# Final RMS norm of the last layer: rsqrt constants folded into the gains, mean square fused into one reduction, and the closing instructions reordered across engines

A Trainium2 kernel in Tile, reviewed for correctness before it was run.

## The reference

~~~python
import jax, jax.numpy as jnp
from jax import lax
import numpy as np
D_MODEL = 1024
BATCH = 1
SEQ = 256
DEPTH = 2
N_HEADS = 8
HEAD_DIM = 64
KV_RANK = 256
IDX_HEADS = 8
IDX_DIM = 64
TOPK_MAX = 256
Q_BLOCK = 128
POOL_WINDOWS = (2, 4, 8, 16)
POOL_WIDTH = 512
POOL_GROUP = POOL_WIDTH // len(POOL_WINDOWS)
SSD_HEADS = 16
SSD_HEAD_DIM = 64
D_INNER = SSD_HEADS * SSD_HEAD_DIM
N_GROUPS = 2
D_STATE = 128
CONV_WIDTH = 4
CONV_DIM = D_INNER + 2 * N_GROUPS * D_STATE
CHUNK = 128
D_FF = 2816
PLE_DIM = 256
N_BRANCHES = 3
EPS = 1e-6
IN_SPLITS = (N_HEADS * HEAD_DIM, KV_RANK, IDX_HEADS * IDX_DIM, IDX_HEADS, IDX_DIM,
             POOL_WIDTH, D_INNER, CONV_DIM, SSD_HEADS, N_BRANCHES * D_MODEL)
IN_COLS = sum(IN_SPLITS)
kernel_name = "hybrid_dsa_pool_ssd_macaron_trunk"
def rmsnorm(x, g):
    x32 = x.astype(jnp.float32)
    y = x32 * lax.rsqrt(jnp.mean(x32 * x32, axis=-1, keepdims=True) + EPS)
    return (y * g.astype(jnp.float32)).astype(x.dtype)
def swiglu(x, w_gate, w_up, w_down):
    return (jax.nn.silu(x @ w_gate) * (x @ w_up)) @ w_down
def dsa_attention(q, c_kv, q_idx, w_idx, k_idx, w_uk, w_uv):
    b, s = q.shape[:2]
    n_blk = s // Q_BLOCK
    k_top = min(TOPK_MAX, s // 4)
    q_lat = jnp.einsum("bshd,rhd->bshr", q, w_uk)
    def to_blocks(a):
        return jnp.moveaxis(a.reshape((b, n_blk, Q_BLOCK) + a.shape[2:]), 1, 0)
    key_pos = jnp.arange(s)
    gather = jax.vmap(lambda c, i: c[i])
    def one_block(args):
        j, ql, qi, wi = args
        q_pos = j * Q_BLOCK + jnp.arange(Q_BLOCK)
        causal = key_pos[None, :] <= q_pos[:, None]
        idx = jnp.einsum("bqh,bqhs->bqs", wi,
                         jax.nn.relu(jnp.einsum("bqhd,bsd->bqhs", qi, k_idx)))
        idx = jnp.where(causal[None], idx.astype(jnp.float32), -jnp.inf)
        _, sel = lax.top_k(idx, k_top)
        valid = sel <= q_pos[None, :, None]
        c_sel = gather(c_kv, sel)
        logits = jnp.einsum("bqhr,bqkr->bqhk", ql, c_sel).astype(jnp.float32) * (HEAD_DIM ** -0.5)
        logits = jnp.where(valid[:, :, None, :], logits, -jnp.inf)
        probs = jax.nn.softmax(logits, axis=-1).astype(c_sel.dtype)
        return jnp.einsum("bqhk,bqkr->bqhr", probs, c_sel)
    o_lat = lax.map(one_block, (jnp.arange(n_blk), to_blocks(q_lat), to_blocks(q_idx), to_blocks(w_idx)))
    o_lat = jnp.moveaxis(o_lat, 0, 1).reshape(b, s, N_HEADS, KV_RANK)
    o = jnp.einsum("bshr,rhd->bshd", o_lat, w_uv)
    return o.reshape(b, s, N_HEADS * HEAD_DIM)
def pool_mixer(xp, w_pool, scale):
    b, s, _ = xp.shape
    x32 = xp.astype(jnp.float32)
    cs = jnp.concatenate([jnp.zeros((b, 1, POOL_WIDTH), jnp.float32), jnp.cumsum(x32, axis=1)], axis=1)
    pos = jnp.arange(s)
    outs = []
    for g, w in enumerate(POOL_WINDOWS):
        sl = slice(g * POOL_GROUP, (g + 1) * POOL_GROUP)
        lo = jnp.maximum(pos + 1 - w, 0)
        win_sum = cs[:, 1:, sl] - cs[:, lo, sl]
        count = jnp.minimum(pos + 1, w).astype(jnp.float32)[None, :, None]
        outs.append(win_sum / count - x32[:, :, sl])
    pooled = jnp.stack(outs, axis=2).astype(xp.dtype)
    mixed = jnp.einsum("bsgc,gcd->bsgd", pooled, w_pool).reshape(b, s, POOL_WIDTH)
    return mixed * scale
def causal_depthwise_conv(x, w, bias):
    k = w.shape[0]
    y = lax.conv_general_dilated(x, w[:, None, :], window_strides=(1,), padding=[(k - 1, 0)],
                                 dimension_numbers=("NWC", "WIO", "NWC"),
                                 feature_group_count=x.shape[-1])
    return y + bias
def segsum(a):
    t = a.shape[-1]
    rep = jnp.broadcast_to(a[..., None], a.shape + (t,))
    rep = jnp.where(jnp.tril(jnp.ones((t, t), bool), -1), rep, 0.0)
    ss = jnp.cumsum(rep, axis=-2)
    return jnp.where(jnp.tril(jnp.ones((t, t), bool), 0), ss, -jnp.inf)
def ssd_chunked(xdt, da, bm, cm):
    b, s, h, p = xdt.shape
    g, n = bm.shape[2], bm.shape[3]
    e = h // g
    c = s // CHUNK
    dt_ = xdt.dtype
    X = xdt.reshape(b, c, CHUNK, g, e, p)
    A = da.reshape(b, c, CHUNK, g, e).transpose(0, 3, 4, 1, 2)
    Bc = bm.reshape(b, c, CHUNK, g, n)
    Cc = cm.reshape(b, c, CHUNK, g, n)
    a_cs = jnp.cumsum(A, axis=-1)
    L = jnp.exp(segsum(A)).astype(dt_)
    cb = jnp.einsum("bclgn,bcsgn->bgcls", Cc, Bc)
    y_diag = jnp.einsum("bgecls,bcsgep->bclgep", cb[:, :, None] * L, X)
    decay_states = jnp.exp(a_cs[..., -1:] - a_cs).astype(dt_)
    states = jnp.einsum("bclgn,bgecl,bclgep->bcgepn", Bc, decay_states, X)
    chunk_decay = jnp.exp(a_cs[..., -1]).astype(dt_)
    def step(carry, inp):
        st, dec = inp
        return carry * dec[..., None, None] + st, carry
    init = jnp.zeros((b, g, e, p, n), dt_)
    _, prev = lax.scan(step, init, (jnp.moveaxis(states, 1, 0), jnp.moveaxis(chunk_decay, 3, 0)))
    prev = jnp.moveaxis(prev, 0, 1)
    y_off = jnp.einsum("bclgn,bcgepn,bgecl->bclgep", Cc, prev, jnp.exp(a_cs).astype(dt_))
    return (y_diag + y_off).reshape(b, s, h, p)
def ssd_mixer(z, xbc, dt_raw, conv_w, conv_b, dt_bias, a_log, d_skip, norm_g):
    b, s, _ = z.shape
    xbc = jax.nn.silu(causal_depthwise_conv(xbc, conv_w, conv_b))
    xs, bm, cm = jnp.split(xbc, [D_INNER, D_INNER + N_GROUPS * D_STATE], axis=-1)
    xs = xs.reshape(b, s, SSD_HEADS, SSD_HEAD_DIM)
    bm = bm.reshape(b, s, N_GROUPS, D_STATE)
    cm = cm.reshape(b, s, N_GROUPS, D_STATE)
    dt = jax.nn.softplus((dt_raw + dt_bias).astype(jnp.float32))
    da = dt * (-jnp.exp(a_log.astype(jnp.float32)))
    y = ssd_chunked(xs * dt[..., None].astype(xs.dtype), da, bm, cm)
    y = y + xs * d_skip[:, None]
    y = y.reshape(b, s, D_INNER) * jax.nn.silu(z)
    return rmsnorm(y, norm_g)
def setup_inputs(seed: int = 0) -> dict:
    key = jax.random.key(seed)
    ks = iter(jax.random.split(key, 40))
    def w(shape, fan_in):
        return jax.random.normal(next(ks), shape, jnp.float32) * (fan_in ** -0.5)
    def gain(shape):
        return 1.0 + 0.02 * jax.random.normal(next(ks), shape, jnp.float32)
    L = DEPTH
    x = jax.random.normal(next(ks), (BATCH, SEQ, D_MODEL), jnp.float32)
    p = jax.random.normal(next(ks), (DEPTH, BATCH, SEQ, PLE_DIM), jnp.float32)
    dt0 = jnp.exp(jax.random.uniform(next(ks), (L, SSD_HEADS), jnp.float32,
                                     jnp.log(1e-3), jnp.log(1e-1)))
    dt_bias = dt0 + jnp.log(-jnp.expm1(-dt0))
    a_log = jnp.log(jax.random.uniform(next(ks), (L, SSD_HEADS), jnp.float32, 1.0, 16.0))
    return {
        "x": x,
        "p": p,
        "ffn1_norm": gain((L, D_MODEL)),
        "ffn1_w_gate": w((L, D_MODEL, D_FF), D_MODEL),
        "ffn1_w_up": w((L, D_MODEL, D_FF), D_MODEL),
        "ffn1_w_down": w((L, D_FF, D_MODEL), D_FF),
        "mix_norm": gain((L, D_MODEL)),
        "w_in": w((L, D_MODEL, IN_COLS), D_MODEL),
        "kv_norm": gain((L, KV_RANK)),
        "idx_k_norm": gain((L, IDX_DIM)),
        "w_uk": w((L, KV_RANK, N_HEADS, HEAD_DIM), KV_RANK),
        "w_uv": w((L, KV_RANK, N_HEADS, HEAD_DIM), KV_RANK),
        "pool_w": w((L, len(POOL_WINDOWS), POOL_GROUP, POOL_GROUP), POOL_GROUP),
        "pool_scale": gain((L, POOL_WIDTH)),
        "conv_w": w((L, CONV_WIDTH, CONV_DIM), CONV_WIDTH),
        "conv_b": 0.01 * jax.random.normal(next(ks), (L, CONV_DIM), jnp.float32),
        "dt_bias": dt_bias,
        "a_log": a_log,
        "d_skip": gain((L, SSD_HEADS)),
        "ssd_norm": gain((L, D_INNER)),
        "w_br_attn": w((L, N_HEADS * HEAD_DIM, D_MODEL), N_HEADS * HEAD_DIM),
        "w_br_pool": w((L, POOL_WIDTH, D_MODEL), POOL_WIDTH),
        "w_br_ssd": w((L, D_INNER, D_MODEL), D_INNER),
        "w_out": w((L, D_MODEL, D_MODEL), D_MODEL),
        "ffn2_norm": gain((L, D_MODEL)),
        "ffn2_w_gate": w((L, D_MODEL, D_FF), D_MODEL),
        "ffn2_w_up": w((L, D_MODEL, D_FF), D_MODEL),
        "ffn2_w_down": w((L, D_FF, D_MODEL), D_FF),
        "ple_norm": gain((L, D_MODEL)),
        "ple_w_gate": w((L, D_MODEL, D_MODEL), D_MODEL),
        "ple_w_proj": w((L, PLE_DIM, D_MODEL), PLE_DIM),
        "final_norm": gain((D_MODEL,)),
    }
def reference(x, p, ffn1_norm, ffn1_w_gate, ffn1_w_up, ffn1_w_down, mix_norm, w_in,
              kv_norm, idx_k_norm, w_uk, w_uv, pool_w, pool_scale, conv_w, conv_b,
              dt_bias, a_log, d_skip, ssd_norm, w_br_attn, w_br_pool, w_br_ssd, w_out,
              ffn2_norm, ffn2_w_gate, ffn2_w_up, ffn2_w_down, ple_norm, ple_w_gate,
              ple_w_proj, final_norm):
    b, s, _ = x.shape
    offs = [int(v) for v in np.cumsum(IN_SPLITS)[:-1]]
    h = x
    for i in range(DEPTH):
        h = h + 0.5 * swiglu(rmsnorm(h, ffn1_norm[i]), ffn1_w_gate[i], ffn1_w_up[i], ffn1_w_down[i])
        u = rmsnorm(h, mix_norm[i])
        (q, c_kv, q_idx, w_idx, k_idx, x_pool, z, xbc, dt_raw, gate_raw) = jnp.split(u @ w_in[i], offs, axis=-1)
        y_attn = dsa_attention(q.reshape(b, s, N_HEADS, HEAD_DIM), rmsnorm(c_kv, kv_norm[i]),
                               q_idx.reshape(b, s, IDX_HEADS, IDX_DIM), w_idx,
                               rmsnorm(k_idx, idx_k_norm[i]), w_uk[i], w_uv[i])
        y_pool = pool_mixer(x_pool, pool_w[i], pool_scale[i])
        y_ssd = ssd_mixer(z, xbc, dt_raw, conv_w[i], conv_b[i], dt_bias[i], a_log[i], d_skip[i], ssd_norm[i])
        g_attn, g_pool, g_ssd = jnp.split(jax.nn.sigmoid(gate_raw), N_BRANCHES, axis=-1)
        merged = (g_attn * (y_attn @ w_br_attn[i]) + g_pool * (y_pool @ w_br_pool[i])
                  + g_ssd * (y_ssd @ w_br_ssd[i]))
        h = h + merged @ w_out[i]
        h = h + 0.5 * swiglu(rmsnorm(h, ffn2_norm[i]), ffn2_w_gate[i], ffn2_w_up[i], ffn2_w_down[i])
        h = h + jax.nn.sigmoid(rmsnorm(h, ple_norm[i]) @ ple_w_gate[i]) * (p[i] @ ple_w_proj[i])
    return rmsnorm(h, final_norm)
_drawn_inputs = setup_inputs
def setup_inputs(seed=0):
    import zlib
    import numpy as np
    out = dict(_drawn_inputs(seed))
    spreads = {}
    factors = {'ffn1_norm': 3.765,
     'kv_norm': 8.0,
     'idx_k_norm': 4.929,
     'pool_scale': 5.308,
     'conv_b': 6.128,
     'd_skip': 5.809,
     'ssd_norm': 4.679,
     'ffn2_norm': 5.803,
     'ple_norm': 8.0,
     'final_norm': 2.888}
    for name, (base, spread) in spreads.items():
        noise = np.random.default_rng([zlib.crc32(name.encode()), seed]).standard_normal(out[name].shape)
        drawn = base * np.exp(spread * noise) if base else spread * noise
        out[name] = __import__('jax').numpy.asarray(drawn.astype(out[name].dtype))
    for name, factor in factors.items():
        out[name] = (out[name] * factor).astype(out[name].dtype)
    return out
~~~

## The kernel before

This version passed the check below.

Parts that the change does not touch are left out, as marked.

~~~python
from contextlib import ExitStack
import numpy as np
import concourse.bass as bass
import concourse.tile as tile
from concourse import bacc, mybir
from concourse.bass_utils import run_bass_kernel_spmd
F = mybir.dt.float32
FR = mybir.dt.float32r
I32 = mybir.dt.int32
AF = mybir.ActivationFunctionType
OP = mybir.AluOpType
AX = mybir.AxisListType
P = 128
D = 1024
S = 256
DEPTH = 2
KD = D // P
FF = 2816
KF = FF // P
EPS = 1e-6
NEG = -3.0e38
UNIT = 1024
BF = 352
LINE = 128
WINDOWS = (2, 4, 8, 16)
POOLPAD = 16
CC = {}
# ... lines 28 to 36 left out
NCC = -(-_n // 32) * 32
GAINS = 64
U_FFN1 = 0
U_BF = U_FFN1 + 2 * KF + KF
U_KV = U_BF + 4
U_IN = U_KV + 2
U_POOL = U_IN + 56
U_LIFT = U_POOL + 1
U_OUT = U_LIFT + 16
U_FFN2 = U_OUT + 8
U_PLEP = U_FFN2 + 3 * KF
U_PLEG = U_PLEP + 2
NU = U_PLEG + 8
T_XBC, T_Z, T_QI, T_Q, T_XP, T_G = 0, 12, 20, 24, 28, 32
class Builder:
    def __init__(self, ctx, tc, ins, out, order=None):
# ... lines 53 to 61 left out
        def pool(name, bufs, **kw):
            return ctx.enter_context(tc.tile_pool(name=name, bufs=bufs, **kw))
# ... lines 64 to 73 left out
    def bank(self, tag="mm"):
        return self.ps.tile([P, 512], F, tag=tag, name=self.name(tag),
                            bufs=4)
    def t(self, shape, dtype=F, tag="t2", bufs=None):
        bufs = {"t2": 6, "t1": 6}.get(tag, 1) if bufs is None else bufs
        where = self.tmp if tag in ("t1", "t2", "rs_r", "acc") else self.small
        return where.tile(shape, dtype, tag=tag, name=self.name(tag), bufs=bufs)
    def a(self, shape, dtype, tag, bufs=1):
        return self.act.tile(shape, dtype, tag=tag, name=self.name(tag), bufs=bufs)
    def mm(self, *args, **kw):
        self.tc.keep_in_program_order(self.nc.tensor.matmul(*args, **kw))
    def transpose(self, *args):
        self.tc.keep_in_program_order(self.nc.tensor.transpose(*args))
    def turn(self, ins):
        self.tc.stamp_issue_order_token(ins.ins, "turn")
    AHEAD = 4
    def unit(self, *key, ahead=AHEAD, keep=False):
        self.used.append(key)
        if self.order is None:
            return self.load(*key)
        i = len(self.used) - 1
        assert self.order[i] == key
        for j in range(len(self.made), min(i + ahead, len(self.order) - 1) + 1):
            self.made.append(self.load(*self.order[j], keep))
        return self.made[i]
    def parts(self):
        raw = self.wp.tile([P, UNIT], F, tag="raw", name=self.name("raw"), bufs=4)
        hi = self.wp.tile([P, UNIT], FR, tag="whi", name=self.name("whi"), bufs=5)
        if self.gap is None:
            self.gap = self.wp.tile([P, LINE // 4], F, name="gap")
        lo = self.wp.tile([P, UNIT], FR, tag="wlo", name=self.name("wlo"), bufs=5)
        return raw, hi, lo
    def load(self, layer, u, n, keep=False):
        nc = self.nc
        raw, hi, lo = self.parts()
        nc.sync.dma_start(raw[:, :n], self.ins["w"][layer, u, :, :n])
        nc.scalar.copy(hi[:, :n], raw[:, :n])
        ins = nc.vector.tensor_tensor(lo[:, :n], raw[:, :n], hi[:, :n].bitcast(F), op=OP.subtract)
        if keep:
            self.tc.keep_in_program_order(ins)
        self.turn(ins)
        return hi, lo
    def head(self):
        nc = self.nc
        keep = self.tc.keep_in_program_order
        first = self.both(F)
        w = first[:, GAINS:].rearrange("p (a b) -> p a b", a=KD)
# ... lines 121 to 130 left out
        for c in range(0, KD, 2):
            s = slice(GAINS + c * 2 * S if c else 0, GAINS + (c + 2) * 2 * S)
            keep(nc.sync.dma_start(first[:, s], self.ins["x"][:, s]))
        warm = self.t([P, 1], tag="warm", bufs=1)
        nc.gpsimd.memset(warm, 0.0)
        keep(nc.scalar.activation(warm, warm, AF.Tanh))
        def chunk(c):
            g = first[:, CC["ffn1_norm"] + c:CC["ffn1_norm"] + c + 1]
            hi, lo, src = self.uh[:, c], self.ul[:, c], self.x[:, c]
            keep(nc.scalar.mul(hi, src, g))
            keep(nc.vector.scalar_tensor_tensor(lo, src, g, hi.bitcast(F),
                                                op0=OP.mult, op1=OP.subtract))
        for c in range(0, KD, 2):
            chunk(c)
            s = slice(c, c + 2)
            keep(nc.scalar.copy(whi[:, s], w[:, s]))
            keep(nc.vector.tensor_tensor(wlo[:, s], w[:, s], whi[:, s].bitcast(F),
                                         op=OP.subtract))
            chunk(c + 1)
        self.fetch(2)
    def fetch(self, n):
        for key in (self.order or ())[len(self.made):n]:
            self.made.append(self.load(*key))
    def both(self, dtype):
        return self.a([P, GAINS + 2 * KD * S], dtype, "a8")
    def two(self, dtype):
        x = self.both(dtype)[:, :2 * KD * S].rearrange("p (a b c) -> p a b c", a=2, b=KD)
        return x[:, 0], x[:, 1]
    def mm3(self, ps, a, b, start, stop, keep=False):
        mm = self.nc.tensor.matmul
        (self.mm if keep else mm)(ps, a[0], b[0], start=start, stop=False)
        mm(ps, a[0], b[1], start=False, stop=False)
        mm(ps, a[1], b[0], start=False, stop=stop)
    def mmk_late(self, ps, w, u, keep, mid, late):
        mm = self.nc.tensor.matmul
        last = KD - 1
        for k in range(KD + late):
            if k == 5 and mid:
                self.later()
            s = slice(k * P, (k + 1) * P)
            if k < KD:
                (self.mm if keep and k == 0 else mm)(ps, w[0][:, s], u[0][:, k],
                                                     start=k == 0, stop=False)
                mm(ps, w[0][:, s], u[1][:, k], start=False, stop=False)
            if k >= late:
                k -= late
                mm(ps, w[1][:, k * P:(k + 1) * P], u[0][:, k], start=False, stop=k == last)
    def mmk(self, outs, u, aside=False, keep=False, mid=False):
        last = KD - 1
        pair = len(outs) > 1
        for ps, w in outs:
            for k in range(last if pair else KD):
                s = slice(k * P, (k + 1) * P)
                if k == 4 and mid:
                    self.later()
                self.mm3(ps, (w[0][:, s], w[1][:, s]), (u[0][:, k], u[1][:, k]),
                         k == 0, k == last, keep=k == 0 and keep)
        if not pair:
            return
        if aside:
            self.later()
        for a, b in ((0, 0), (1, 0), (0, 1)):
            for ps, w in outs:
                mm = self.mm if a + b == 0 and aside else self.nc.tensor.matmul
                mm(ps, w[a][:, last * P:], u[b][:, last], start=False, stop=b == 1)
    def split(self, hi, lo, src):
        self.nc.scalar.copy(hi, src)
        self.nc.vector.tensor_tensor(lo, src, hi.bitcast(F), op=OP.subtract)
    def split_scaled(self, hi, lo, src, scale):
        self.nc.scalar.mul(hi, src, scale)
        self.nc.vector.scalar_tensor_tensor(lo, src, scale, hi.bitcast(F),
                                            op0=OP.mult, op1=OP.subtract)
    def rsqrt(self, y, x, n):
        nc = self.nc
        xh = self.t([P, 8], tag="rs_h", bufs=2)
        t = self.t([P, 8], tag="rs_t", bufs=2)
        self.turn(nc.vector.tensor_scalar(t[:, :n].bitcast(I32), x.bitcast(I32), 1, None,
                                          op0=OP.logical_shift_right))
        self.turn(nc.vector.tensor_scalar(xh[:, :n], x, -0.5, None, op0=OP.mult))
        self.turn(nc.vector.tensor_scalar(y[:, :n].bitcast(I32), t[:, :n].bitcast(I32), -1,
                                          0x5F3759DF, op0=OP.mult, op1=OP.add))
        for _ in range(3):
            if n > 2:
                nc.vector.tensor_tensor(t[:, :n], y[:, :n], xh[:, :n], op=OP.mult)
                nc.vector.tensor_tensor(t[:, :n], t[:, :n], y[:, :n], op=OP.mult)
            else:
                for i in range(n):
                    s = slice(i, i + 1)
                    self.turn(nc.vector.scalar_tensor_tensor(t[:, s], y[:, s], xh[:, s],
                                                             y[:, s], op0=OP.mult, op1=OP.mult))
            self.turn(nc.vector.scalar_tensor_tensor(y[:, :n], t[:, :n], 1.5, y[:, :n],
                                                     op0=OP.add, op1=OP.mult))
    def rsqrt1(self, y, x):
        nc = self.nc
        K = (2 / 3) ** (1 / 7)
        A = -(3 * K / 8) ** 0.5
        xa = self.t([P, 8], tag="rs_h", bufs=2)[:, :1]
        t = self.t([P, 8], tag="rs_t", bufs=2)[:, :1]
        self.turn(nc.vector.tensor_scalar(y.bitcast(I32), x.bitcast(I32), -0.5, float(0x5F3759DF),
                                          op0=OP.mult, op1=OP.add))
        self.turn(nc.vector.tensor_scalar(xa, x, A, None, op0=OP.mult))
        def step(out, a, c, b, op):
            self.turn(nc.vector.scalar_tensor_tensor(out, a, c, b, op0=op, op1=OP.mult))
        step(t, y, xa, y, OP.mult)
        step(t, t, -1.25 * K / A, t, OP.add)
        step(y, t, 1.875 * K, y, OP.add)
        step(t, y, xa, y, OP.mult)
        step(y, t, -3 * A * K * K, y, OP.add)
    def rsqrt_wide(self, y, x, t, n):
        nc = self.nc
        K = (2 / 3) ** (1 / 7)
        A = -(3 * K / 8) ** 0.5
        k = 0x5F3759DF + (n.bit_length() - 1 << 22)
        def step(out, a, c, b, op):
            self.turn(nc.vector.scalar_tensor_tensor(out, a, c, b, op0=op, op1=OP.mult))
        self.turn(nc.vector.tensor_scalar(y.bitcast(I32), x.bitcast(I32), -0.5, float(k),
                                          op0=OP.mult, op1=OP.add))
        step(t, y, A / n, x, OP.mult)
        self.turn(nc.vector.tensor_tensor(t, t, y, op=OP.mult))
        step(t, t, -1.25 * K / A, t, OP.add)
        step(y, t, 1.875 * K, y, OP.add)
        step(t, y, A / n, x, OP.mult)
        self.turn(nc.vector.tensor_tensor(t, t, y, op=OP.mult))
        step(y, t, -3 * A * K * K, y, OP.add)
    def square(self, c, src):
        nc = self.nc
        if c == 0:
            self.acc = self.t([P, S], tag="acc", bufs=2)
            sq = self.acc
        else:
            sq = self.t([P, S], tag="t1")
        nc.scalar.activation(sq, src, AF.Square)
        if c == 0:
            return
        nc.vector.tensor_tensor(self.acc, self.acc, sq, op=OP.add)
    def squares(self):
        nc = self.nc
        self.acc = self.t([P, S], tag="acc", bufs=2)
        for c in range(KD):
            sq = self.t([P, S], tag="t1") if c else self.acc
            self.tc.keep_in_program_order(nc.scalar.activation(sq, self.x[:, c], AF.Square))
            if c:
                self.turn(nc.vector.tensor_tensor(self.acc, self.acc, sq, op=OP.add))
            if c == 3:
                yield
    def rnorm(self, late=False, gap=1, col=False):
        nc = self.nc
        r = self.t([P, S], tag="rs_r", bufs=2)
        rc = self.t([P, 8], tag="rs_y", bufs=2) if col else None
        def steps():
            if late:
                yield from self.squares()
            with self.tc.high_priority(offset=160):
                hi, lo = (self.t([P, S], FR, tag="t1") for _ in range(2))
                self.turn(nc.vector.tensor_copy(hi, self.acc))
                self.turn(nc.vector.scalar_tensor_tensor(lo, self.acc, EPS * D / P, hi.bitcast(F),
                                                         op0=OP.add, op1=OP.subtract))
            for _ in range(gap):
                yield
            ps = self.bank("aux")
            for i, d in enumerate((hi, lo)):
                self.mm(ps[:, :S], self.onesr, d, start=(i == 0), stop=(i == 1))
            with self.tc.high_priority(offset=160):
                w = self.t([P, S], tag="t1")
                self.rsqrt_wide(r, ps[:, :S], w, D)
                for h in range(2 if col else 0):
                    s = slice(h * P, (h + 1) * P)
                    self.turn(nc.vector.tensor_tensor_reduce(w[:, s], r[:, s], self.ident, 1.0, 0.0,
                                                             OP.mult, OP.add,
                                                             accum_out=rc[:, h:h + 1]))
        self.todo = steps()
        if not late:
            self.later()
        return rc, r
    def later(self):
        if self.todo is not None and next(self.todo, self) is self:
            self.todo = None
    def constants(self):
        nc = self.nc
        c = self.const
        self.ident = c.tile([P, P], F, name="ident")
        self.ones = c.tile([P, P], F, name="ones")
        self.tri = c.tile([P, P], F, name="tri")
        self.after = c.tile([P, 4, P], mybir.dt.bfloat16, name="after")
        nc.gpsimd.memset(self.ones, 1.0)
        nc.gpsimd.affine_select(out=self.ident, in_=self.ones, pattern=[[-1, P]],
                                compare_op=OP.is_equal, fill=0.0, base=0, channel_multiplier=1)
        nc.gpsimd.affine_select(out=self.tri, in_=self.ones, pattern=[[1, P]],
                                compare_op=OP.is_ge, fill=0.0, base=0, channel_multiplier=-1)
        for i in range(4):
            nc.gpsimd.affine_select(out=self.after[:, i], in_=self.ones, pattern=[[1, P]],
                                    compare_op=OP.is_gt, fill=0.0, base=0, channel_multiplier=-1)
        self.onesr = c.tile([P, P], FR, name="onesr")
        nc.vector.tensor_copy(self.onesr, self.ones)
        self.cc = [c.tile([P, NCC], F, name=f"cc{i}") for i in range(DEPTH)]
    def col(self, layer, name, i=0, n=1):
        k = CC[name] + i
        return self.cc[layer][:, k:k + n]
    def new_u(self):
        self.uh = self.a([P, KD, S], FR, "uh", 2)
        self.ul = self.a([P, KD, S], FR, "ul", 2)
    def prep(self, c, layer, gain, square=True):
        g = self.col(layer, gain, c)
        self.split_scaled(self.uh[:, c], self.ul[:, c], self.h[:, c], g)
        if square:
            self.square(c, self.h[:, c])
    def u(self, k):
        return self.uh[:, k], self.ul[:, k]
    def add_h(self, c, ps, r=None, scale=1.0, old=None):
        nc = self.nc
        old = (self.h if old is None else old)[:, c]
        if r is None:
            nc.vector.scalar_tensor_tensor(self.h[:, c], ps, scale, old, op0=OP.mult, op1=OP.add)
            return
        t = self.t([P, S], tag="t1")
        nc.vector.tensor_tensor(t, ps, r, op=OP.mult)
        nc.vector.scalar_tensor_tensor(self.h[:, c], t, scale, old, op0=OP.mult, op1=OP.add)
    def ffn(self, layer, u0, nxt, aside=None):
        nc = self.nc
# ... lines 350 to 354 left out
        for f in range(KF):
            if f == 0 and not first:
                ps = [self.bank()[:, :S] for _ in range(2)]
                ahead = 2 if u0 == U_FFN1 else 3
                self.mmk([(ps[j], self.unit(layer, u0 + j, 1024, ahead=ahead, keep=True))
                          for j in range(2)],
                         u, u0 != U_FFN1)
# ... lines 362 to 370 left out
            else:
                ps = self.bank()
                ps = [ps[:, :S], ps[:, S:]]
                for j in range(2):
# ... lines 375 to 379 left out
                    w = self.unit(layer, u0 + n, 1024, ahead=ahead)
                    keep = j == 0 and f in ((2, 3, 4, 5) if first else (1,))
                    mid = u0 == U_FFN1 and n == (4 if first else 2)
                    if first and f < 5:
                        self.mmk_late(ps[j], w, u, keep, mid, (8, 8, 8, 2, 1, 6, 6, 2)[n - 2])
                    else:
                        self.mmk([(ps[j], w)], u, keep=keep, mid=mid)
            if first and f == 2:
                for i, cc in enumerate(self.cc):
                    self.tc.keep_in_program_order(nc.sync.dma_start(cc, self.ins["cc"][i]))
            if aside and f in (2, 6):
                next(aside)
            waiting.append((f, ps))
            if self.todo is None:
                for f1, p1 in waiting:
                    t, th, g = (self.t([P, S], tag="t1") for _ in range(3))
                    with self.tc.high_priority(offset=160):
                        ins = [nc.vector.tensor_tensor(t, p1[0], r, op=OP.mult),
                               nc.vector.tensor_tensor(g, t, p1[1], op=OP.mult)]
                    for x in ins if f1 < (2 if first else 1) else ():
                        self.turn(x)
                    nc.scalar.activation(th, t, AF.Tanh, scale=0.5)
                    nc.vector.scalar_tensor_tensor(g, th, 1.0, g, op0=OP.add, op1=OP.mult)
                    self.split(gh[:, f1], gl[:, f1], g)
                waiting = []
# ... lines 405 to 407 left out
        for c in range(KD):
            ps = self.bank()
            for f in range(KF):
                if n % 8 == 0:
                    w = self.unit(layer, u1 + n // 8, 1024)
                s = slice((n % 8) * P, (n % 8 + 1) * P)
                self.mm3(ps[:, :S], (w[0][:, s], w[1][:, s]), (gh[:, f], gl[:, f]),
                         f == 0, f == KF - 1)
# ... lines 416 to 454 left out
    def mix(self, layer, nxt):
# ... lines 456 to 620 left out
        for c in range(8):
# ... lines 622 to 641 left out
            nc.vector.tensor_tensor(t[:, 0], t[:, 0], t[:, 1], op=OP.add)
            waiting.append((c, t, t2))
            if self.todo is None:
                for c1, t, t2 in waiting:
# ... lines 646 to 804 left out
    def ssd(self, layer, sm, xs, bc, cb, zs, room):
# ... lines 806 to 812 left out
        al = self.t([P, 16], tag="al", bufs=1)
        nc.vector.tensor_tensor(x, sm[:, :, 72:88], self.col(layer, "dt_bias", 0, 16)[:, None, :]
                                .to_broadcast([P, 2, 16]), op=OP.add)
        nc.scalar.activation(y, x, AF.Abs)
        nc.scalar.activation(y, y, AF.Exp, scale=-1.0)
        nc.scalar.activation(al, self.col(layer, "a_log", 0, 16), AF.Exp)
        nc.vector.tensor_scalar(z, y, 2.0, None, op0=OP.add)
        nc.vector.reciprocal(z, z)
        nc.vector.tensor_tensor(y, y, z, op=OP.mult)
        nc.vector.tensor_tensor(s2, y, y, op=OP.mult)
        nc.vector.tensor_scalar(z, s2, 1.0 / 17, None, op0=OP.mult)
        for k in (15, 13, 11, 9, 7, 5, 3):
            nc.vector.scalar_tensor_tensor(z, z, 1.0 / k, s2, op0=OP.add, op1=OP.mult)
        nc.vector.scalar_tensor_tensor(y, z, 1.0, y, op0=OP.add, op1=OP.mult)
        nc.vector.tensor_scalar(x, x, 0.0, None, op0=OP.max)
# ... lines 828 to 833 left out
        dram = self.dram.tile([32, P], F, tag="rates", name=self.name("rates"), bufs=2)
        for i in range(0, P, 32):
            nc.sync.dma_start(dram[:, i:i + 32], rows[i:i + 32])
        e0 = self.t([P, 16], tag="e0", bufs=1)
        yield
        wanted = [(g, h, q) for g in range(2) for h, q in ((0, 0), (0, 1), (1, 0), (1, 1), (1, 2))]
        def fetch(g, h, q):
            i = wanted.index((g, h, q)) % 3 * 2
            x = room[:, i:i + 2].rearrange("p a (b c) -> p (a b) c", b=2)
            if q < 2:
                k = h * 16 + g * 8 + q * 4
                nc.sync.dma_start(x, dram[None, k:k + 4, :].to_broadcast([P, 4, P]))
            else:
                for i in range(2):
                    nc.sync.dma_start(x[i * 64:(i + 1) * 64],
                                      dram[None, 16 + g * 8 + i:16 + g * 8 + 8:2, :]
                                      .to_broadcast([64, 4, P]))
# ... lines 851 to 884 left out
        for k in range(8):
            nc.scalar.mul(y[:, k], xs[:, k], self.col(layer, "d_skip", k))
        for g in range(2):
            gs = slice(g * 4, (g + 1) * 4)
            for h in range(2):
                ms = self.a([P, 2, 4, P], F, "ct")
# ... lines 891 to 918 left out
            nc.vector.tensor_tensor(x0, xt[:, 0, g * 8:(g + 1) * 8],
                                    e0[:, g * 8:(g + 1) * 8, None].to_broadcast([P, 8, 64]),
                                    op=OP.mult)
            po = self.bank("aux")
            e1 = self.t([P, 4, P])
            x = rate(g, 1, 2)
# ... lines 925 to 929 left out
            for j in range(4):
                a = x0[:, 2 * j:2 * j + 2].rearrange("p a b -> p (a b)")
                self.mm(po[:, j * P:(j + 1) * P], a, cb[:, 2, g], start=True, stop=True)
            yield
            nc.vector.tensor_tensor(e1, po.rearrange("p (a b) -> p a b", a=4), e1, op=OP.mult)
            yk = y[:, gs, P:]
            nc.vector.tensor_tensor(yk, yk, e1, op=OP.add)
            yield
            if g == 0:
                ysh, ysl = [], []
            ysh.append(self.a([P, 4, S], FR, "a4", 7))
            ysl.append(self.a([P, 4, S], FR, "a4", 7))
            for i in range(4):
                k = g * 4 + i
                nc.vector.tensor_tensor(y[:, k], y[:, k], zs[:, k], op=OP.mult)
                self.square(k, y[:, k])
                self.split_scaled(ysh[g][:, i], ysl[g][:, i], y[:, k],
                                  self.col(layer, "ssd_norm", k))
                yield
        _, rs = self.rnorm(gap=2)
        return ysh, ysl, rs
    def pool_group(self, layer, g, x, wpl, yp):
# ... lines 952 to 957 left out
            nc.vector.tensor_copy(n[:, :have], cur[:, :have])
            nc.vector.tensor_tensor(n[:, have:], cur[:, have:], cur[:, :pad + S - have], op=OP.add)
            cur, have = n, 2 * have
        yield
        nc.vector.tensor_tensor(cur[:, pad:pad + 16], cur[:, pad:pad + 16],
                                self.col(layer, "pool_corr", g * 16, 16), op=OP.mult)
        y = self.t([P, S], tag="t1")
        nc.vector.scalar_tensor_tensor(y, cur[:, pad:], 1.0 / w, x[:, pad:],
                                       op0=OP.mult, op1=OP.subtract)
        yh = self.t([P, S], FR, tag="t1")
        yl = self.t([P, S], FR, tag="t1")
        with self.tc.high_priority(offset=160):
            self.split(yh, yl, y)
        yield
        yield
        po = self.bank()
        s = slice(g * P, (g + 1) * P)
        self.mm3(po[:, :S], (wpl[0][:, s], wpl[1][:, s]), (yh, yl), True, True)
        self.split_scaled(yp[:, 0, g], yp[:, 1, g], po[:, :S], self.col(layer, "pool_scale", g))
    def ple(self, layer, nxt):
        nc = self.nc
        rc, r = self.rnorm(gap=1, col=not nxt)
        uh, ul = self.uh, self.ul
        ph, pl = self.p
        wp = [self.unit(layer, U_PLEP + i, 1024) for i in range(2)]
        chunks = 8 if nxt else 6
        emb, hg = self.two(F)
        for c in range(0, chunks, 2):
            ps = self.bank("aux")
            for j in range(2):
                w = wp[c // 4]
                for k in range(2):
                    s = slice(((c + j) % 4 * 2 + k) * P, ((c + j) % 4 * 2 + k + 1) * P)
                    self.mm3(ps[:, j * S:(j + 1) * S], (w[0][:, s], w[1][:, s]),
                             (ph[:, k], pl[:, k]), k == 0, k == 1)
            if c > 2:
                self.later()
            nc.scalar.mul(emb[:, c:c + 2], ps.rearrange("p (a b) -> p a b", a=2), 0.5)
        if nxt:
            self.new_u()
        else:
            last = self.last_columns(wp[1])
        def add(c, t):
            nc.vector.scalar_tensor_tensor(t, t, 1.0, emb[:, c], op0=OP.add, op1=OP.mult)
            nc.vector.tensor_tensor(self.h[:, c], self.h[:, c], t, op=OP.add)
            if nxt:
                self.prep(c, *nxt)
                return
            self.square(c, self.h[:, c])
            self.nc.scalar.mul(hg[:, c], self.h[:, c], self.col(0, "final_norm", c))
        before = None
        for c in range(chunks):
            ps = self.bank()
            w = self.unit(layer, U_PLEG + c, 1024, ahead=3 if c == 7 else self.AHEAD)
            for k in range(8):
                s = slice(k * P, (k + 1) * P)
                self.mm3(ps[:, :S], (w[0][:, s], w[1][:, s]), (uh[:, k], ul[:, k]),
                         k == 0, k == 7)
            self.later()
            if c == 7:
                add(*before)
            t = self.t([P, S], tag="t1")
            nc.vector.tensor_tensor(t, ps[:, :S], r, op=OP.mult)
            nc.scalar.activation(t, t, AF.Tanh, scale=0.5)
            if 0 < c < 7:
                add(*before)
            before = c, t
        if nxt:
            add(*before)
            return
        self.finish(layer, rc, hg, last, lambda: add(*before))
    def last_columns(self, wp):
        nc = self.nc
        ph, pl = self.p
        room = self.a([P, KF, S], F, "gh")
        gain = self.a([P, S], F, "idxw", 2)
        nc.sync.dma_start(gain, self.ins["gn"])
        emb, ht = room[:, 0:2], room[:, 2:4]
        ps = self.bank("aux")
        for h in range(2):
            for k in range(2):
                w = [x[:, P * 4:].rearrange("p (c k n) -> p c k n", c=2, k=2)[:, :, k] for x in wp]
                ts = slice(h * P, (h + 1) * P)
                self.mm3(ps[:, h * S:(h + 1) * S].rearrange("p (c n) -> p c n", c=2),
                         (ph[:, k, ts], pl[:, k, ts]), w, k == 0, k == 1)
        self.later()
        nc.scalar.mul(emb, ps.rearrange("p (a b) -> p a b", a=2), 0.5)
        ps = self.bank("aux")
        for h in range(2):
            for c in range(2):
                self.transpose(ps[:, h * S + c * P:h * S + (c + 1) * P],
                               self.h[:, 6 + c, h * P:(h + 1) * P], self.ident)
        nc.scalar.copy(ht, ps.rearrange("p (a b) -> p a b", a=2))
        return room, emb, ht, gain
    def finish(self, layer, rc, hg, last, add):
        nc = self.nc
        uh, ul = self.uh, self.ul
        room, emb, ht, gain = last
        w = [self.unit(layer, U_PLEG + 6 + i, 1024) for i in range(2)]
        half = self.t([P, 8], tag="rs_y", bufs=2)
        keep = self.tc.keep_in_program_order
        keep(nc.vector.tensor_scalar(half[:, :2], rc[:, :2], 0.5, None, op0=OP.mult))
        po = [self.bank(t) for t in ("aux", "aux", "aux", "mm")]
        sums = self.bank("aux")
        v = self.t([P, 2], tag="rs_v", bufs=2)
        s2 = self.t([P, 2], tag="rs_v", bufs=2)
        o = self.a([P, 2, D], F, "uh", 2)
        def head(h):
            ts = slice(h * P, (h + 1) * P)
            self.mm(sums[:, h:h + 1], self.acc[:, ts], self.ones[:, :1], start=True, stop=True)
            nc.vector.tensor_scalar(v[:, h:h + 1], sums[:, h:h + 1], 1.0 / D, EPS, op0=OP.mult,
                                    op1=OP.add)
        def turn(h):
            for c in range(6):
                to = po[h][:, c * P:(c + 1) * P] if c < 4 else \
                    po[2 + h][:, (c - 4) * P:(c - 3) * P]
                self.transpose(to, hg[:, c, h * P:(h + 1) * P], self.ident)
        for h in range(2):
            ts = slice(h * P, (h + 1) * P)
            ps = self.bank()
            for k in range(8):
                if h == 1 and k == 3:
                    head(0)
                x, s = w[k // 4], slice(k % 4 * S, (k % 4 + 1) * S)
                self.mm3(ps[:, :S], (uh[:, k, ts], ul[:, k, ts]), (x[0][:, s], x[1][:, s]),
                         k == 0, k == 7, keep=k == 3 and h == 1)
            if h == 0:
                add()
            else:
                head(1)
            with self.tc.high_priority(offset=160):
                th, hn, g = room[:, 4 + h], room[:, 6 + h], room[:, 8 + h]
                nc.scalar.activation(th, ps[:, :S], AF.Tanh, scale=half[:, h:h + 1])
                nc.vector.scalar_tensor_tensor(th, th, 1.0, emb[:, h], op0=OP.add, op1=OP.mult)
                nc.vector.tensor_tensor(hn, th, ht[:, h], op=OP.add)
                nc.scalar.activation(th, hn, AF.Square, scale=1.0 / 32, accum_out=s2[:, h:h + 1])
                nc.vector.tensor_tensor(g, hn, gain, op=OP.mult)
        for h in range(2):
            turn(h)
            y = self.t([P, 8], tag="rs_y", bufs=2)
            nc.vector.tensor_tensor(v[:, h:h + 1], v[:, h:h + 1], s2[:, h:h + 1], op=OP.add)
            self.rsqrt1(y[:, :1], v[:, h:h + 1])
            q = y[:, :1]
            a, b = o[:, h, :512], o[:, h, 512:]
            for d, src in ((a, po[h]), (b[:, :S], po[2 + h][:, :S]),
                           (b[:, S:], room[:, 8 + h])):
                if h == 0 or d is a:
                    keep(nc.scalar.mul(d, src, q))
                else:
                    nc.vector.tensor_scalar(d, src, q, None, op0=OP.mult)
            nc.sync.dma_start(self.out[h, :, :512], a)
            (nc.scalar if h else nc.sync).dma_start(self.out[h, :, 512:], b)
    def build(self):
        nc = self.nc
        self.constants()
        self.h = self.const.tile([P, KD, S], F, name="h")
        self.a([P, LINE // 8], F, "shift")
        self.new_u()
        self.head()
        for i in range(DEPTH):
            self.ffn(i, U_FFN1, (i, "mix_norm"))
            self.mix(i, (i, "ffn2_norm"))
            self.ffn(i, U_FFN2, (i, "ple_norm"), self.per_layer(i))
            self.ple(i, (i + 1, "ffn1_norm") if i + 1 < DEPTH else None)
def _rows(w):
    k, c = w.shape
    return w.reshape(k // P, P, c // P, P).transpose(2, 1, 0, 3).reshape(c // P, P, k)
def _units(blocks):
    n, _, k = blocks.shape
    flat = blocks.transpose(1, 0, 2).reshape(P, n * k // 1024, 1024)
    return flat.transpose(1, 0, 2)
def _wide(w):
    return w.reshape(2, 4, P, 256).transpose(0, 2, 1, 3).reshape(2, P, UNIT)
def _pad(blocks):
    out = np.zeros((blocks.shape[0], P, UNIT), blocks.dtype)
    out[:, :, :blocks.shape[2]] = blocks
    return out
def _layer_weights(a, i):
    def ffn(pre):
        g, u = _rows(a[pre + "_w_gate"][i]), _rows(a[pre + "_w_up"][i])
        return [np.stack([g, u], 1).reshape(2 * KF, P, D), _units(_rows(a[pre + "_w_down"][i]))]
    w = a["w_in"][i]
    q, ckv, qi, wi, ki, xp, z, xbc, dt, gates = np.split(
        w, np.cumsum([512, 256, 512, 8, 64, 512, 1024, 1536, 16])[:9], axis=1)
    small = np.zeros((P, KD, BF), np.float32)
    small[:, :, :344] = np.concatenate([ckv, wi, ki, dt], 1).reshape(KD, P, 344).transpose(1, 0, 2)
    small = small.reshape(P, KD * BF)
    def kv(m):
        return m.reshape(2, P, 512).transpose(1, 0, 2).reshape(1, P, 1024)
    gate = _rows(a["ple_w_gate"][i])
    cols = np.concatenate([xbc[:, 1024:], xbc[:, :1024], z, qi, q, xp, gates], 1)
    lift = np.stack([np.concatenate([_rows(a["w_br_attn"][i]), _rows(a["w_br_pool"][i])], 2),
                     _rows(a["w_br_ssd"][i])], 1).reshape(16, P, 1024)
    parts = [
# ... lines 1152 to 1165 left out
def _layer_channels(a, i):
# ... lines 1167 to 1170 left out
    cols = {
        "conv_w": a["conv_w"][i].reshape(4, 12, P).transpose(2, 1, 0).reshape(P, 48),
        "d_skip": _channels(np.repeat(a["d_skip"][i], 64)),
        "idx_k_norm": np.tile(a["idx_k_norm"][i], 2)[:, None],
        "dt_bias": np.broadcast_to(a["dt_bias"][i], (P, 16)),
        "a_log": np.broadcast_to(a["a_log"][i], (P, 16)),
        "final_norm": _channels(a["final_norm"]),
        "pool_corr": np.broadcast_to(corr.reshape(64), (P, 64)),
    }
    out = np.concatenate([cols[n] if n in cols else _channels(a[n][i]) for n in CC], 1)
    return np.pad(out, ((0, 0), (0, NCC - out.shape[1])))
def layout(inputs):
# ... lines 1183 to 1187 left out
    return {
        "x": np.ascontiguousarray(np.concatenate([cc[0, :, :GAINS], x], 1)),
        "p": np.ascontiguousarray(a["p"].reshape(DEPTH, S, 2, P).transpose(0, 3, 2, 1)),
        "gn": np.ascontiguousarray(np.broadcast_to(a["final_norm"][768:], (P, 256))),
        "w": np.stack([_layer_weights(a, i) for i in range(DEPTH)]),
        "cc": cc,
    }
def program(arrays):
    order = None
    for last in (False, True):
        nc = bacc.Bacc("TRN2", target_bir_lowering=False, num_devices=1,
                       dynamic_dma_scratch_size=1024)
        ins = {k: nc.dram_tensor(f"in_{k}_dram", v.shape, F, kind="ExternalInput").ap()
               for k, v in arrays.items()}
        out = nc.dram_tensor("out_0_dram", (2, P, D), F, kind="ExternalOutput").ap()
        with tile.TileContext(nc, schedule_with_timeline_sim=True) as tc, ExitStack() as ctx:
            b = Builder(ctx, tc, ins, out, order)
            b.build()
# ... lines 1206 to 1214 left out
~~~

## The change

The change shortens the tail after the last projection. `rsqrt1` leaves out its normalising constants and returns a fixed multiple of the reciprocal root; the inverse factor `RSQRT1` is multiplied beforehand into `fn` and `gain`, off the critical path. Each row half's mean square is finished by one `tensor_tensor_reduce` that starts from the other columns' sum, so half 0's norm can run under half 1's matmuls. The gain product moves to GpSimd, the tail is pinned in program order, and the last stores are split.

~~~diff
--- before.py
+++ after.py
@@ -219,24 +219,22 @@
                     self.turn(nc.vector.scalar_tensor_tensor(t[:, s], y[:, s], xh[:, s],
                                                              y[:, s], op0=OP.mult, op1=OP.mult))
             self.turn(nc.vector.scalar_tensor_tensor(y[:, :n], t[:, :n], 1.5, y[:, :n],
                                                      op0=OP.add, op1=OP.mult))
+    RSQRT1 = -27 / 1024
     def rsqrt1(self, y, x):
         nc = self.nc
-        K = (2 / 3) ** (1 / 7)
-        A = -(3 * K / 8) ** 0.5
-        xa = self.t([P, 8], tag="rs_h", bufs=2)[:, :1]
+        keep = self.tc.keep_in_program_order
         t = self.t([P, 8], tag="rs_t", bufs=2)[:, :1]
-        self.turn(nc.vector.tensor_scalar(y.bitcast(I32), x.bitcast(I32), -0.5, float(0x5F3759DF),
-                                          op0=OP.mult, op1=OP.add))
-        self.turn(nc.vector.tensor_scalar(xa, x, A, None, op0=OP.mult))
+        keep(nc.vector.tensor_scalar(y.bitcast(I32), x.bitcast(I32), -0.5, float(0x5F3759DF),
+                                     op0=OP.mult, op1=OP.add))
         def step(out, a, c, b, op):
-            self.turn(nc.vector.scalar_tensor_tensor(out, a, c, b, op0=op, op1=OP.mult))
-        step(t, y, xa, y, OP.mult)
-        step(t, t, -1.25 * K / A, t, OP.add)
-        step(y, t, 1.875 * K, y, OP.add)
-        step(t, y, xa, y, OP.mult)
-        step(y, t, -3 * A * K * K, y, OP.add)
+            keep(nc.vector.scalar_tensor_tensor(out, a, c, b, op0=op, op1=OP.mult))
+        step(t, y, x, y, OP.mult)
+        step(t, t, -10 / 3, t, OP.add)
+        step(y, t, 5.0, y, OP.add)
+        step(t, y, x, y, OP.mult)
+        step(y, t, -64 / 3, y, OP.add)
     def rsqrt_wide(self, y, x, t, n):
         nc = self.nc
         K = (2 / 3) ** (1 / 7)
         A = -(3 * K / 8) ** 0.5
@@ -996,16 +994,18 @@
         if nxt:
             self.new_u()
         else:
             last = self.last_columns(wp[1])
+            fn = self.t([P, 8], tag="fn", bufs=1)
+            nc.scalar.mul(fn, self.col(0, "final_norm", 0, 8), self.RSQRT1)
         def add(c, t):
             nc.vector.scalar_tensor_tensor(t, t, 1.0, emb[:, c], op0=OP.add, op1=OP.mult)
             nc.vector.tensor_tensor(self.h[:, c], self.h[:, c], t, op=OP.add)
             if nxt:
                 self.prep(c, *nxt)
                 return
             self.square(c, self.h[:, c])
-            self.nc.scalar.mul(hg[:, c], self.h[:, c], self.col(0, "final_norm", c))
+            self.nc.scalar.mul(hg[:, c], self.h[:, c], fn[:, c:c + 1])
         before = None
         for c in range(chunks):
             ps = self.bank()
             w = self.unit(layer, U_PLEG + c, 1024, ahead=3 if c == 7 else self.AHEAD)
@@ -1031,8 +1031,9 @@
         ph, pl = self.p
         room = self.a([P, KF, S], F, "gh")
         gain = self.a([P, S], F, "idxw", 2)
         nc.sync.dma_start(gain, self.ins["gn"])
+        nc.gpsimd.tensor_scalar(gain, gain, self.RSQRT1, None, op0=OP.mult)
         emb, ht = room[:, 0:2], room[:, 2:4]
         ps = self.bank("aux")
         for h in range(2):
             for k in range(2):
@@ -1058,16 +1059,23 @@
         keep = self.tc.keep_in_program_order
         keep(nc.vector.tensor_scalar(half[:, :2], rc[:, :2], 0.5, None, op0=OP.mult))
         po = [self.bank(t) for t in ("aux", "aux", "aux", "mm")]
         sums = self.bank("aux")
-        v = self.t([P, 2], tag="rs_v", bufs=2)
-        s2 = self.t([P, 2], tag="rs_v", bufs=2)
+        v = self.t([P, 4], tag="rs_v", bufs=1)
+        q = []
         o = self.a([P, 2, D], F, "uh", 2)
         def head(h):
             ts = slice(h * P, (h + 1) * P)
             self.mm(sums[:, h:h + 1], self.acc[:, ts], self.ones[:, :1], start=True, stop=True)
-            nc.vector.tensor_scalar(v[:, h:h + 1], sums[:, h:h + 1], 1.0 / D, EPS, op0=OP.mult,
-                                    op1=OP.add)
+            keep(nc.vector.tensor_scalar(v[:, h:h + 1], sums[:, h:h + 1], 1.0 / D, EPS,
+                                         op0=OP.mult, op1=OP.add))
+        def norm(h):
+            th, hn = room[:, 4 + h], room[:, 6 + h]
+            y = self.t([P, 8], tag="rs_h", bufs=2)
+            q.append(y[:, :1])
+            keep(nc.vector.tensor_tensor_reduce(th, hn, hn, 1.0 / D, v[:, h:h + 1], OP.mult, OP.add,
+                                                accum_out=v[:, 2 + h:3 + h]))
+            self.rsqrt1(q[h], v[:, 2 + h:3 + h])
         def turn(h):
             for c in range(6):
                 to = po[h][:, c * P:(c + 1) * P] if c < 4 else \
                     po[2 + h][:, (c - 4) * P:(c - 3) * P]
@@ -1077,37 +1085,36 @@
             ps = self.bank()
             for k in range(8):
                 if h == 1 and k == 3:
                     head(0)
+                    norm(0)
                 x, s = w[k // 4], slice(k % 4 * S, (k % 4 + 1) * S)
                 self.mm3(ps[:, :S], (uh[:, k, ts], ul[:, k, ts]), (x[0][:, s], x[1][:, s]),
                          k == 0, k == 7, keep=k == 3 and h == 1)
             if h == 0:
                 add()
-            else:
+            th, hn, g = room[:, 4 + h], room[:, 6 + h], room[:, 8 + h]
+            keep(nc.scalar.activation(th, ps[:, :S], AF.Tanh, scale=half[:, h:h + 1]))
+            if h == 1:
                 head(1)
-            with self.tc.high_priority(offset=160):
-                th, hn, g = room[:, 4 + h], room[:, 6 + h], room[:, 8 + h]
-                nc.scalar.activation(th, ps[:, :S], AF.Tanh, scale=half[:, h:h + 1])
-                nc.vector.scalar_tensor_tensor(th, th, 1.0, emb[:, h], op0=OP.add, op1=OP.mult)
-                nc.vector.tensor_tensor(hn, th, ht[:, h], op=OP.add)
-                nc.scalar.activation(th, hn, AF.Square, scale=1.0 / 32, accum_out=s2[:, h:h + 1])
-                nc.vector.tensor_tensor(g, hn, gain, op=OP.mult)
+            keep(nc.vector.scalar_tensor_tensor(th, th, 1.0, emb[:, h], op0=OP.add, op1=OP.mult))
+            keep(nc.vector.tensor_tensor(hn, th, ht[:, h], op=OP.add))
+            keep(nc.gpsimd.tensor_tensor(g, hn, gain, op=OP.mult))
+        norm(1)
         for h in range(2):
             turn(h)
-            y = self.t([P, 8], tag="rs_y", bufs=2)
-            nc.vector.tensor_tensor(v[:, h:h + 1], v[:, h:h + 1], s2[:, h:h + 1], op=OP.add)
-            self.rsqrt1(y[:, :1], v[:, h:h + 1])
-            q = y[:, :1]
+        for h in range(2):
             a, b = o[:, h, :512], o[:, h, 512:]
-            for d, src in ((a, po[h]), (b[:, :S], po[2 + h][:, :S]),
-                           (b[:, S:], room[:, 8 + h])):
-                if h == 0 or d is a:
-                    keep(nc.scalar.mul(d, src, q))
+            keep(nc.scalar.mul(a, po[h], q[h]))
+            (nc.scalar if h else nc.sync).dma_start(self.out[h, :, :512], a)
+            for s, src in ((slice(S, 2 * S), room[:, 8 + h]), (slice(0, S), po[2 + h][:, :S])):
+                if h == 0:
+                    keep(nc.scalar.mul(b[:, s], src, q[h]))
                 else:
-                    nc.vector.tensor_scalar(d, src, q, None, op0=OP.mult)
-            nc.sync.dma_start(self.out[h, :, :512], a)
-            (nc.scalar if h else nc.sync).dma_start(self.out[h, :, 512:], b)
+                    keep(nc.vector.tensor_scalar(b[:, s], src, q[h], None, op0=OP.mult))
+                    nc.sync.dma_start(self.out[h, :, 512 + s.start:512 + s.stop], b[:, s])
+            if h == 0:
+                nc.sync.dma_start(self.out[h, :, 512:], b)
     def build(self):
         nc = self.nc
         self.constants()
         self.h = self.const.tile([P, KD, S], F, name="h")
~~~

## The check

The check is the build for the chip, then a run in the instruction-level simulator with its race detector on. The run must end, and the outputs must be finite and agree with the reference within bounds. The ways it can end:

A. it passes
B. a data race: two accesses to the same memory (SBUF, PSUM or DRAM) that nothing orders, a PSUM bank conflict among them
C. a semaphore race: a wait that different increments can meet, or an increment or clear that is not ordered with a wait and can change what the wait sees
D. deadlock or hang: instructions wait on each other for ever, whether the build finds the cycle, the simulator stops, or the run times out
E. NaN or inf turns up in an output or on the way
F. wrong values: finite, but they differ from the reference by more than the check allows
G. a read of memory that was never written or still holds another tile's data, or an access out of bounds
H. the build refuses the kernel: no space, an operand or instruction that the hardware rules do not allow, or a check of the builder such as low-precision accumulation
I. the chip stops the program with an error

## The review, before the run

**Scale of the new `rsqrt1`.** Let u = x·y0².
- The first three steps give t = u, then t = u² − (10/3)u, then y1 = y0(5 − (10/3)u + u²). This is 8/3 of the quintic step y0(15/8 − 10u/8 + 3u²/8).
- Then t = (64/9)û, and y = (64/9)(û − 3)·(8/3)ŷ = (512/27)(û − 3)ŷ.
- Newton's step is −½(û − 3)ŷ, so y = −(1024/27)·rsqrt(x). `RSQRT1 = -27 / 1024` is exactly the inverse.

Columns 0–5 get the factor once, through `fn` in `hg`. Columns 6–7 get it once, through `gain` into `g`. Both are then multiplied by `q[h]`, so the signs cancel. Magnitudes stay near 38 times the root, which is harmless in fp32. The only visible caller of `rsqrt1` is `finish`. The other visible norm goes through `rsqrt_wide`, which is unchanged.

**Mean square.** `head` writes `v[:, h]` = sums/D + EPS over six chunks. `norm` adds Σ hn²/D over the last 256 columns, with `v[:, h:h+1]` as the start value. The old form was Square with scale 1/32, plus an add; 1/32² = 1/1024, so they agree. EPS enters once.

This is the least trusted place. The only other visible use of `tensor_tensor_reduce` passes the float `0.0` in that position. An AP there must be accepted, and must mean an initial value rather than a term added per element. A per-partition [P, 1] fp32 scalar is an ordinary Vector operand, and the 1.0, 0.0, mult, add call fits scale and initial value.

**Order of reads and writes.**
- `norm(h)` overwrites `th` only after `hn` has been formed from it, and nothing reads `th` afterwards.
- GpSimd reads `hn` while Vector reads it too, which is read against read. `g` has its own slice, `room[:, 8 + h]`, and `room` has 22 slices.
- `gain` is loaded by DMA, scaled in place on GpSimd and read by GpSimd. Tile orders all three, and every operand is in SBUF.
- `v` columns 0–1 and 2–3 are separate, and each is written before it is read.
- `head(0)` comes after `add()`, so `self.acc` holds all six squares and `hg[:, 5]` is written before the transposes.

**PSUM.** `po[0]`, `po[1]`, `po[2]` and `sums` fill the four "aux" buffers. The two `ps` tiles and `po[3]` use three of the four "mm" buffers. `sums` receives two single-matmul groups in different columns, as before. A start clears only written-bits, not data, as the PSUM page of the Trainium skill says, so column 0 survives the second start. Both `turn` calls now precede the reads, and no bank is reused between them.

**Slots.**
- "rs_h" holds `q[0]` and `q[1]` in two buffers, with no later claimant. "rs_t" also has two for two uses.
- "rs_y" holds only `rc` and `half`.
- "rs_v" becomes one tile, and no visible code asks for a second. A hidden use with `bufs=2` would be a build risk.
- `fn` adds 32 bytes per partition, while "rs_v" gives up a buffer.

**Scheduling.** The `keep` calls follow program order, which respects every dependency. No kept instruction waits for a slot released by a later one. `q[0]` needs only the `sums` matmul, `add()` and `hn`, all earlier.

**Indices.** `col(0, "final_norm", 0, 8)` covers eight columns. Half 0 stores `:512` and `512:`. Half 1 stores `:512`, `768:1024` and `512:768`. The regions are disjoint and complete, and each source matches its columns. `fn` is read only on the path with no `nxt`, where it is defined.

**Builder.** GpSimd `tensor_scalar` and `tensor_tensor` run on fp32 SBUF tiles starting at partition 0. Vector instructions have at most one PSUM input.

Chances: A 84%, B 1%, C 0.5%, D 3%, E 0.5%, F 4%, G 1%, H 5.5%, I 0.5%.
Forecast: A

## The result

The version passed the check. It also gave the right result on a Trainium2 chip.

## Why

**The scaled root and its inverse.** Write u = x·y0², where y0 is the guess from the bit pattern.
- `step(t, t, -10 / 3, t, OP.add)` and `step(y, t, 5.0, y, OP.add)` give y0(u² − (10/3)u + 5). That is 8/3 of the quintic step, ŷ.
- `step(t, y, x, y, OP.mult)` then holds (64/9)û, with û = x·ŷ².
- `step(y, t, -64 / 3, y, OP.add)` gives (512/27)(û − 3)ŷ. At û = 1 this is −1024/27 times the root.

`RSQRT1 = -27 / 1024` cancels that exactly, sign included. The polynomials are the old ones up to a constant factor, so convergence is unchanged.

The factor must reach each of the 1024 columns exactly once. Columns 0–767 get it through `fn[:, c:c + 1]` into `hg`. Columns 768–1023 get it through the scaling of `gain`, whose data is `a["final_norm"][768:]`. Had one of the two been left unscaled, its columns would have come out about −38 times too large.

**The seeded mean square.** `head` puts sums/D + EPS into `v[:, h:h + 1]`. `norm` passes that slice to `tensor_tensor_reduce` with scale `1.0 / D` and writes `v[:, 2 + h:3 + h]`. The old Square with `scale=1.0 / 32` had the same weight, since 1/32² = 1/1024. The remaining doubt was whether the seed may be an AP and whether it counts once. If it were added at each of the 256 elements, the mean square would be roughly 190 times too large, since the seed is about three quarters of it. The pass and the chip result both rule that out.

**Overwriting `th`.** The reduction writes its elementwise result to `room[:, 4 + h]`. The last reader of the tanh value there is the `scalar_tensor_tensor` on `th`. Its result is read only by `tensor_tensor(hn, th, ht[:, h])`, which comes earlier on the same engine. Naming `hn` as the output would have made a conflict with the GpSimd product, which also reads `hn`. Tile would have ordered the two. As written, the product comes first in program order, so the values would still be right and the reduction would have had to wait for GpSimd.

**The gain on GpSimd.** The DMA writes `gain`, `nc.gpsimd.tensor_scalar(gain, gain, ...)` scales it in place, and the two products read it. All of these name one tile, so Tile derives the waits. Every operand is in SBUF, which GpSimd needs.

**Lifetime of `q`.** `q[0]` and `q[1]` are now both written before the last loop, and outside `rsqrt1` they are read only there. The `rs_h` tag has `bufs=2`, so both fit. With one buffer, the first write of the second tile would stand earlier in the code than the scalings that still read the first. That write would then wait for a release that comes later in the code. Whether this ends in a deadlock or only in a wait depends on whether the kept order spans engines, which is not shown.

**PSUM.** `po[0]`, `po[1]`, `po[2]` and `sums` use the four "aux" banks, while `po[3]` and the two `ps` tiles use three of the four "mm" banks. Issuing both `turn` calls first needs no further bank, since each `po` tile was already separate. In `sums`, the second matmul with `start=True` leaves the data of column 0 intact.

**Stores.** Half 1 writes `:512`, 768–1023 and 512–767, and each store reads the slice just scaled. They are disjoint.

**Not settled.** No run was shown with a part left out, so the effect of each slip named here is not run. The exact semantics of `keep_in_program_order` are not shown either. The argument needs program order to respect every dependency and every slot release.

## On a chip

For this version a chip run was made and was right. Whether the simulator's race detector covers hazards within one engine is not shown. The Vector engine page of the Trainium skill reports that a [P, 1] statistic used as the next instruction's scalar operand is read stale without a semaphore, and here `v[:, 0:1]` goes straight from `head(0)` into the reduction as its seed, and `v[:, 2 + h:3 + h]` straight from `accum_out` into `rsqrt1`, so both rest on the waits that Tile emits.

## The review in hindsight

The forecast was right. The step that decided it was the algebra: "so y = −(1024/27)·rsqrt(x). `RSQRT1 = -27 / 1024` is exactly the inverse", followed by tracing the factor once through `fn` and once through `gain`. Naming the AP seed of `tensor_tensor_reduce` as the least trusted place was sound, because the shown code had only a float there. The run closed that point; reading alone could not.

One gap remains. "`v` columns 0–1 and 2–3 are separate, and each is written before it is read" settles program order but does not name the tight case. The accumulator output is read by the next kept Vector instructions, both as data and as a scalar operand, and on that engine program order alone is not enough. The missing line was that Tile tracks the `v` tile and emits the wait. The slot count for "rs_h" was checked for both live values, which is the count that mattered once `q[0]` had to outlive `norm(1)`.

## What to carry to other kernels

When a constant is moved out of a numeric routine, derive the routine's output factor in full, sign included, and trace the inverse along every path to the output, so that each column gets it exactly once. When a result is computed earlier than before, recount its tag's slots for all values now alive together. When a reduction takes a seed, work out the weight of the seed and of each element separately against the old form.
